# A change to a kernel

A Trainium2 kernel in Tile. Each change is traced through the code before it is run; then its result is given, and at the end why.

## The inputs

From the reference program:

~~~python
D_MODEL = 1024
BATCH = 1
SEQ = 1024
DEPTH = 1
GLA_HEADS = 4
GLA_KEY_DIM = D_MODEL // 2
GLA_VALUE_DIM = D_MODEL
GLA_HEAD_K = GLA_KEY_DIM // GLA_HEADS
GLA_HEAD_V = GLA_VALUE_DIM // GLA_HEADS
GATE_RANK = 16
GATE_NORMALIZER = 16.0
CHUNK = 64
POOL_GROUPS = 4
POOL_WIDTH = D_MODEL // 2
POOL_GROUP_W = POOL_WIDTH // POOL_GROUPS
POOL_OUT_GROUP_W = D_MODEL // POOL_GROUPS
POOL_WINDOWS = (2, 4, 8, 16)
N_BRANCHES = 2
D_FF = -(-8 * D_MODEL // (3 * 256)) * 256
IN_WIDTH = 2 * GLA_KEY_DIM + 2 * GLA_VALUE_DIM + 2 * GATE_RANK + POOL_WIDTH + N_BRANCHES * D_MODEL
EPS = 1e-6
ML_HEADS = 4
ML_QK = 64
ML_V = 128
ML_CONV = 4
ML_CHUNK = 64
MLA_HEADS = 8
MLA_NOPE = 64
MLA_ROPE = 32
MLA_V = 64
MLA_Q_RANK = 256
MLA_KV_RANK = 128
ROPE_THETA = 10000.0
Q_BLOCK = 128
D_FF_2 = 4 * D_MODEL
ML_WIDTH = ML_HEADS * ML_V
MLA_WIDTH = MLA_HEADS * MLA_V
MIX_WIDTH = ML_WIDTH + MLA_WIDTH
QK_COLS = 2 * ML_HEADS * ML_QK
GATE_COLS = 2 * ML_HEADS
_drawn_inputs = setup_inputs
def setup_inputs(seed=0):
    out = dict(first_inputs(seed))
    for name, value in second_inputs(seed + 1).items():
        if name != "x":
            out[name + "_2"] = value
    return out
def setup_inputs(seed=0):
    import zlib
    import numpy as np
    out = dict(_drawn_inputs(seed))
    spreads = {}
    factors = {'b_decay_fwd': 3.6,
     'b_decay_bwd': 3.493,
     'conv_b_2': 23.009,
     'q_norm_2': 6.955,
     'kv_norm_2': 4.3,
     'ml_head_norm_2': 8.0}
    for name, (base, spread) in spreads.items():
        noise = np.random.default_rng([zlib.crc32(name.encode()), seed]).standard_normal(out[name].shape)
        drawn = base * np.exp(spread * noise) if base else spread * noise
        out[name] = jnp.asarray(drawn.astype(out[name].dtype))
    for name, factor in factors.items():
        out[name] = (out[name] * factor).astype(out[name].dtype)
    return out
~~~

## The kernel

This version passes the check below. Parts that the changes do not touch are left out, as marked.

~~~python
from contextlib import ExitStack
import numpy as np
import concourse.bass as bass
import concourse.tile as tile
from concourse import mybir
from concourse._compat import with_exitstack
from concourse.masks import make_identity
F32 = mybir.dt.float32
F32R = mybir.dt.float32r
BF16 = mybir.dt.bfloat16
I32 = mybir.dt.int32
AF = mybir.ActivationFunctionType
ALU = mybir.AluOpType
AX = mybir.AxisListType
PSUM = bass.MemoryType.PSUM
DRAM = bass.MemoryType.DRAM
P = 128
S = 1024
D = 1024
NT = S // P
KD = D // P
HALF = 512
EPS = 1e-6
# ... lines 24 to 30 stand in the diff
FF = 2816
FF2 = 4096
@with_exitstack
def tile_blocks(ctx, tc, A, out):
    nc = tc.nc
    act, dve, pool, pe, dma = nc.scalar, nc.vector, nc.gpsimd, nc.tensor, nc.sync
    def open_pool(es, name, bufs=1, **kw):
        return es.enter_context(tc.tile_pool(name=name, bufs=bufs, reuse_waits="tile", **kw))
    uid = [0]
    def nm(base):
        uid[0] += 1
        return f"{base}{uid[0]}"
    def f(ap):
        return ap.bitcast(F32)
    const = ctx.enter_context(tc.tile_pool(name="const", bufs=1))
# ... lines 46 to 50 left out
    def open_w(nraw=0):
        es = ExitStack()
        W.update(b=open_pool(es, nm("wb")), nraw=nraw, es=es, turn=[])
    def w_either(shape, dtype, n):
        if not W["turn"]:
            W["turn"] = [0, 1, 1, 0]
        return (W["b"] if W["turn"].pop(0) else wa).tile(shape, dtype, tag="w", name=nm(n), bufs=3)
# ... lines 58 to 67 left out
    ident = const.tile([P, P], F32, name="ident")
    make_identity(nc, ident)
    mhalf = const.tile([P, 8], F32, name="mhalf")
    pool.memset(mhalf, -0.5)
    def split(hl_hi, hl_lo, src):
        act.copy(out=hl_hi, in_=src)
        dve.tensor_sub(out=hl_lo, in0=src, in1=hl_hi)
# ... lines 75 to 85 left out
    def wview(w, k0, kn, c0, cn):
        return w[k0 * P:(k0 + kn) * P, c0:c0 + cn].rearrange("(k p) n -> p k n", p=P)
# ... lines 88 to 100 left out
    def panel(src, c0):
        return load_w([wview(src, 0, KD, c0, P)], KD)
    def fm_psum(w, X, half):
        ps = psum_big("psf")
        mm3(ps, [((w[:, 0, k], w[:, 1, k]), act_k(X, k, half)) for k in range(KD)])
        return ps
    def tok_weights(src, segs, a=4, place=None):
        return [load_w([wview(src, a * kg, a, c0, cn) for c0, cn in segs], a, place) for kg in range(KD // a)]
    def tok_psum(ps, X, t, ws):
        a = KD // len(ws)
        mm3(ps, [(act_tok(X, k, t), (ws[k // a][:, 0, k % a, :], ws[k // a][:, 1, k % a, :])) for k in range(KD)])
    def rstd_of(ss, n, width, out, tmp):
        dve.tensor_scalar(out=tmp, in0=ss, scalar1=1.0 / n, scalar2=EPS, op0=ALU.mult, op1=ALU.add)
        pool.tensor_tensor(out=out, in0=tmp, in1=mhalf[:, 0:width], op=ALU.pow)
    def norm_rows(tp, x, g, dst, junk):
        st = tp.tile([P, 4], F32, tag="st", name=nm("st"), bufs=4)
        act.activation(out=junk, in_=x, func=AF.Square, accum_out=st[:, 0:1])
        rstd_of(st[:, 0:1], D, 1, st[:, 2:3], st[:, 1:2])
        dve.scalar_tensor_tensor(out=dst, in0=x, scalar=st[:, 2:3], in1=g, op0=ALU.mult, op1=ALU.mult)
    def norm_add(tp, x, g, res, cuts=1, eng=pool):
        st = tp.tile([P, 4], F32, tag="st", name=nm("st"), bufs=4)
        xg = tp.tile([P, D], F32, tag="xn", name=nm("xg"), bufs=2)
        n = D // cuts
        cc = [slice(i * n, (i + 1) * n) for i in range(cuts)]
        for i, c in enumerate(cc):
            junk = tp.tile([P, D], BF16, tag="junk", name=nm("junk"), bufs=1)
            act.activation(out=junk[:, c], in_=x[:, c], func=AF.Square, accum_out=st[:, i:i + 1])
            eng.tensor_mul(out=xg[:, c], in0=x[:, c], in1=g[:, c])
        if cuts > 1:
            dve.tensor_add(out=st[:, 0:1], in0=st[:, 0:1], in1=st[:, 1:2])
        rstd_of(st[:, 0:1], D, 1, st[:, 2:3], st[:, 3:4])
        for c in cc:
            dve.scalar_tensor_tensor(out=res[:, c], in0=xg[:, c], scalar=st[:, 2:3], in1=res[:, c], op0=ALU.mult, op1=ALU.add)
            yield c
    def to_fm(pst, tag, xn, X, t):
        half, o = t // 4, (t % 4) * P
        for g in range(2):
            ps = pst.tile([P, 4, P], F32, tag=tag, name=nm("pt"))
            for j in range(4):
                k = 4 * g + j
                pe.transpose(ps[:, j, :], xn[:, k * P:(k + 1) * P], ident)
            d = X[g][half]
            split(d[:, :, 0, o:o + P], d[:, :, 1, o:o + P], ps)
    def bcast_row(tp_, src, n, tag, bufs=1):
        t = tp_.tile([P, n], F32, tag=tag, name=nm(tag), bufs=bufs)
        dma.dma_start(out=t, in_=src.partition_broadcast(P))
# ... lines 147 to 176 left out
        dma.dma_start(out=xt, in_=x_tok[t * P:(t + 1) * P, :])
# ... lines 178 to 181 left out
    def proj_v_tile(h, ws, t):
        if t == 0:
            v_un[h] = up.tile([P, NT, 2, 256], F32R, tag="u", name=nm("v"), bufs=6)
# ... lines 185 to 194 left out
    wlr_raw = za.tile([P, KD, 32], F32, name="wlr_raw")
    wlr = za.tile([P, 2, KD, 3, 32], F32R, name="wlr")
# ... lines 197 to 200 left out
    def decay_weights():
        for i, n in enumerate(("b_decay_fwd", "b_decay_bwd")):
            dma.dma_start(out=bdec[:, i, :], in_=A[n][0].rearrange("(h p) -> p h", p=P))
        dma.dma_start(out=wlr_raw, in_=wview(w_in, 0, KD, 3072, 32))
        for i in range(3):
            act.copy(out=wlr[:, 0, :, i], in_=wlr_raw)
# ... lines 207 to 213 left out
    for t in range(NT):
        xt = xts.pop(t)
        if t + 3 < NT:
# ... lines 217 to 223 left out
        if t % 4 == 3:
            hf = t // 4
            c = slice(hf * HALF, (hf + 1) * HALF)
            ps = ps0.tile([P, 512], F32, tag="z", name=nm("pl"))
            mm3(ps[0:96], [((wlr[:, 0, k].rearrange("p a b -> p (a b)"), wlr[:, 1, k].rearrange("p a b -> p (a b)")), act_k(hT, k, hf)) for k in range(KD)])
            act.copy(out=lrT[:, c], in_=ps[0:96])
            dve.tensor_sub(out=lrT[32:64, c], in0=ps[32:64], in1=lrT[32:64, c])
    act.copy(out=wst, in_=wraw)
# ... lines 232 to 234 left out
    for h0 in range(0, GH, 2):
# ... lines 236 to 238 left out
        for i, (h, d) in enumerate(items):
            e, a = e4[:, i], a4[:, i]
            for hf in range(2):
                c = slice(hf * HALF, (hf + 1) * HALF)
                ps = ps0.tile([P, 512], F32, tag="z", name=nm("psz"))
                pe.matmul(ps, wst[:, d, h * P:(h + 1) * P], lrT[:, c], start=True, stop=True)
                act.activation(out=e[:, c], in_=ps, func=AF.Abs, bias=bdec[:, d, h:h + 1])
                dve.tensor_scalar(out=a[:, c], in0=ps, scalar1=bdec[:, d, h:h + 1], scalar2=0.0, op0=ALU.add, op1=ALU.min)
        act.activation(out=e4, in_=e4, func=AF.Exp, scale=-1.0)
        act.activation(out=e4, in_=e4, func=AF.Ln, bias=1.0)
        for i, (h, d) in enumerate(items):
            e, a = e4[:, i], a4[:, i]
            pool.tensor_sub(out=a, in0=a, in1=e)
            if d == 0:
                dve.tensor_tensor_scan(out=e, data0=cmask[:, 0:S], data1=a, initial=0.0, op0=ALU.mult, op1=ALU.add)
            else:
                dve.tensor_tensor_scan(out=e[:, ::-1], data0=cmask[:, 1:S + 1][:, ::-1], data1=a[:, ::-1], initial=0.0, op0=ALU.mult, op1=ALU.add)
            dma.dma_start(out=p_scr[d, h], in_=e)
    q_t, k_t = {}, {}
    def proj_qk(h):
        for d_, c0, tag, sc in ((q_t, 0, "q", float(P) ** -0.5), (k_t, 512, "k", 1.0)):
            w = panel(w_in, c0 + h * P)
            t = ga_.tile([P, S], F32, tag=tag, name=nm(tag), bufs=2)
            for hf in range(2):
                ps = fm_psum(w, hT, hf)
                act.activation(out=t[:, hf * HALF:(hf + 1) * HALF], in_=ps, func=AF.Copy, scale=sc)
                d_[h] = t
                yield
    def proj_head(h):
        yield from proj_qk(h)
        if h > 0:
            ws = v_weights(h)
            for t in range(NT):
                proj_v_tile(h, ws, t)
                yield
    def gate_panel(i):
# ... lines 275 to 277 left out
        for hf in range(2):
            ps = fm_psum(w, hT, hf)
            tt = ga_.tile([P, HALF], F32, tag="tg", name=nm("tg"), bufs=2)
            act.activation(out=tt, in_=ps, func=AF.Tanh, scale=0.5)
# ... lines 282 to 293 left out
        for _ in proj_head(h):
# ... lines 295 to 301 left out
        dma.dma_start(out=pv, in_=p_scr[d, h][:, c])
# ... lines 303 to 337 left out
        ps = psm.tile([P, 512], F32, tag="tr", name=nm("pk"))
# ... lines 339 to 356 left out
    def gla_group(i):
# ... lines 358 to 363 left out
        for j in ((0, 1) if d == 0 else (1, 0)):
            t = 2 * g + j
            v = v_un[h][:, t]
            S_prev, st = state.get((h, d), (None, None))
            sc = psm.tile([P, 512], F32, tag="sc", name=nm("sc"))
# ... lines 369 to 380 left out
            if d == 1:
                s_ = gp.tile([P, P], F32, tag="sb", name=nm("sb"), bufs=8)
                act.copy(out=s_[64:128], in_=sc[64:128, 0:P])
                act.copy(out=s_[0:64, 0:64], in_=sc[0:64, 128:192])
                sb[h, t] = s_
                if st is not None:
                    po = psm.tile([P, 512], F32, tag="o", name=nm("po"))
                    mm3(po[:, 0:256], [inter(qhl, j, st)])
                    o_ = gp.tile([P, 256], F32, tag="ob", name=nm("ob"), bufs=7)
                    act.copy(out=o_, in_=po[:, 0:256])
                    ob[h, t] = o_
            else:
                s_ = sb.pop((h, t))
                act.copy(out=s_[0:64, 64:128], in_=sc[0:64, 64:128])
                dve.copy_predicated(s_[0:64, 0:64], selu[0:64, 0:64], sc[0:64, 0:64])
                dve.copy_predicated(s_[64:128, 64:128], selu[64:128, 64:128], sc[64:128, 128:192])
                sh = gp.tile([P, 2, P], F32R, tag="sh", name=nm("sh"), bufs=2)
                act.copy(out=sh[:, 0], in_=s_)
                pool.tensor_sub(out=sh[:, 1], in0=s_, in1=sh[:, 0])
                po = psm.tile([P, 512], F32, tag="o", name=nm("po"))
                prs = [((sh[:, 0], sh[:, 1]), (v[:, 0], v[:, 1]))]
                if st is not None:
                    prs.insert(0, inter(qhl, j, st))
                mm3(po[:, 0:256], prs)
                gla_out(h, t, po, ob.pop((h, t), None))
    ostage = {}
    def gla_out(h, t, po, o_b):
        o_ = gp.tile([P, 256], F32, tag="on", name=nm("on"), bufs=2)
        if o_b is None:
            act.copy(out=o_, in_=po[:, 0:256])
        else:
            dve.tensor_add(out=o_, in0=po[:, 0:256], in1=o_b)
        st = gp.tile([P, 4], F32, tag="gst", name=nm("gst"), bufs=4)
        jk = gp.tile([P, 256], BF16, tag="gj", name=nm("gj"), bufs=1)
        act.activation(out=jk, in_=o_, func=AF.Square, accum_out=st[:, 0:1])
        rstd_of(st[:, 0:1], 256, 1, st[:, 2:3], st[:, 1:2])
        act.activation(out=o_, in_=o_, func=AF.Copy, scale=st[:, 2:3])
        ps = psm.tile([P, 512], F32, tag="tr", name=nm("pon"))
        for j in range(2):
            pe.transpose(ps[:, j * P:(j + 1) * P], o_[:, j * P:(j + 1) * P], ident)
# ... lines 421 to 423 left out
        act.copy(out=os_[:, :, (t % 2) * P:(t % 2 + 1) * P], in_=ps[:, 0:256].rearrange("p (j s) -> p j s", j=2))
# ... lines 425 to 427 left out
    for h in range(GH):
        if 0 < h < GH - 1:
            for _ in proj_head(h + 1):
                pass
        for _ in range(PANELS[h]):
            i = next(n_panels)
            for _ in (gate_panel(i) if i < 16 else r_panel(i - 16)):
                pass
        with tc.high_priority(offset=GLA_AHEAD):
# ... lines 437 to 439 left out
    ps2 = open_pool(ctx, "ps2", bufs=2, space=PSUM)
    def psum_y(n):
        return ps2.tile([P, 512], F32, tag="y", name=nm(n), bufs=2)
# ... lines 443 to 446 left out
    dma.dma_start(out=gn, in_=A["gla_norm"][0].rearrange("(k p) -> p k", p=P))
    dve.tensor_scalar(out=gn, in0=gn, scalar1=0.5, scalar2=None, op0=ALU.mult)
    psc = const.tile([P, 8], F32, name="psc")
    dma.dma_start(out=psc, in_=A["pool_scale"][0].rearrange("(k p) -> p k", p=P))
    edge = pp.tile([P, 4, 2, 8], F32, name="edge")
    dma.dma_start(out=edge, in_=A["pool_edge"].rearrange("g s e -> (g s e)").partition_broadcast(P))
    og = [[sbuf_u("og") for h in range(2)], [None, None]]
    wpr = pp.tile([P, 4, 256], F32, tag="pd", name="wpr", bufs=2)
    dma.dma_start(out=wpr, in_=A["w_pool_group"][0].rearrange("g k n -> k g n"))
    wpool = pp.tile([P, 2, 4, 256], F32R, name="wpool")
    split(wpool[:, 0], wpool[:, 1], wpr)
    def pool_group(g):
# ... lines 459 to 464 left out
        for hf in range(2):
            ps = fm_psum(w, hT, hf)
            act.copy(out=u[:, 8 + hf * HALF:8 + (hf + 1) * HALF], in_=ps)
        n = S + win - 1
        src, o = u, 8 - hw
        step = 1
        while step < win:
            n -= step
            dst = pp.tile([P, S + 16], F32, tag="pd", name=nm("pd"), bufs=2)
            dve.tensor_add(out=dst[:, 0:n], in0=src[:, o:o + n], in1=src[:, o + step:o + step + n])
            src, o = dst, 0
            step *= 2
        dve.tensor_mul(out=src[:, 0:8], in0=src[:, 0:8], in1=edge[:, g, 0, :])
        dve.tensor_mul(out=src[:, S - 8:S], in0=src[:, S - 8:S], in1=edge[:, g, 1, :])
        dve.scalar_tensor_tensor(out=src[:, 0:S], in0=src[:, 0:S], scalar=1.0 / win, in1=u[:, 8:8 + S], op0=ALU.mult, op1=ALU.subtract)
        pl = pp.tile([P, 2, S], F32R, tag="pl", name=nm("pl"), bufs=1)
        split(pl[:, 0], pl[:, 1], src[:, 0:S])
        return pl
    def pool_out(g, pl):
        for e in range(2):
# ... lines 485 to 487 left out
            pool.tensor_scalar(out=tb, in0=tb, scalar1=1.0, scalar2=psc[:, j:j + 1], op0=ALU.add, op1=ALU.mult)
            for hf in range(2):
                c = slice(hf * HALF, (hf + 1) * HALF)
                ps = psum_y("psp")
# ... lines 492 to 494 left out
    def gate_r(j):
        if j >= N_SR:
            w = panel(w_in, 2048 + j * P)
        on = tpp.tile([P, S], F32, tag="on", name=nm("on"), bufs=2)
        dma.dma_start(out=on, in_=on_scr[j * P:(j + 1) * P, :])
        for hf in range(2):
            c = slice(hf * HALF, (hf + 1) * HALF)
# ... lines 502 to 504 left out
            else:
                ps = fm_psum(w, hT, hf)
                act.activation(out=tt, in_=ps, func=AF.Tanh, scale=0.5)
                dve.scalar_tensor_tensor(out=tt, in0=tt, scalar=1.0, in1=ps, op0=ALU.add, op1=ALU.mult)
            dve.scalar_tensor_tensor(out=tt, in0=on[:, c], scalar=gn[:, j:j + 1], in1=tt, op0=ALU.mult, op1=ALU.mult)
# ... lines 510 to 522 left out
    for j in range(8):
        w = panel(A["w_branch_gla"][0], j * P)
        ta = tpp.tile([P, S], F32, tag="on", name=nm("ta"), bufs=2)
        dma.dma_start(out=ta, in_=ta_scr[j * P:(j + 1) * P, :])
        yb = ogp.tile([P, S], F32, tag="yb", name=nm("yb"), bufs=2)
        dma.dma_start(out=yb, in_=yb_scr[j * P:(j + 1) * P, :])
        for hf in range(2):
            c = slice(hf * HALF, (hf + 1) * HALF)
            ps = fm_psum(w, og, hf)
            dve.scalar_tensor_tensor(out=ta[:, c], in0=ta[:, c], scalar=1.0, in1=ps, op0=ALU.add, op1=ALU.mult)
            pool.tensor_add(out=ta[:, c], in0=ta[:, c], in1=yb[:, c])
            o_ = mg[j // 4][hf]
            act.activation(out=o_[:, j % 4, 0], in_=ta[:, c], func=AF.Copy, scale=0.5)
            dve.scalar_tensor_tensor(out=o_[:, j % 4, 1], in0=ta[:, c], scalar=0.5, in1=f(o_[:, j % 4, 0]), op0=ALU.mult, op1=ALU.subtract)
# ... lines 537 to 545 left out
    for t in range(NT):
        xt = xps[t // 4].tile([P, D], F32, tag="x1", name=nm("x1"), bufs=4)
        dma.dma_start(out=xt, in_=x_tok[t * P:(t + 1) * P, :])
        x1.append(xt)
    g_ffn = bcast_row(tpp, A["norm_ffn"], D, "gb")
    h2 = {}
    def out_proj(src, X, fn, last, ws=None):
# ... lines 553 to 556 left out
        for qd in range(2):
            ws = ws or tok_weights(src, [(qd * 256, 256)])
            for t in range(NT):
                quarter(qd, ws, t)
            ws = None
        wl = [tok_weights(src, [(qd * 256, 256)]) for qd in (2, 3)]
        stages = len(last)
        for t in range(NT + stages - 1):
            if t < NT:
                quarter(2, wl[0], t)
                quarter(3, wl[1], t)
            for k in range(stages):
                if 0 <= t - k < NT:
                    last[k](t - k)
    def add_x1(qd, t, ps):
        c = slice(qd * 256, (qd + 1) * 256)
        dve.tensor_add(out=x1[t][:, c], in0=x1[t][:, c], in1=ps)
    def to_blocks(xn, B, t):
        if t == 0:
            B.update(B11=sbuf_u("b11"), B21=sbuf_u("b21"))
        if t == 4:
            B.update(B22=sbuf_u("b22"), T=up.tile([P, KD, HALF], F32, tag="u", name=nm("T"), bufs=6))
        o = (t % 4) * P
        c = slice(o, o + P)
        for g in range(2):
            ps = ps2.tile([P, 4, P], F32, tag="tr", name=nm("pt"))
            for j in range(4):
                k = 4 * g + j
                pe.transpose(ps[:, j, :], xn[:, k * P:(k + 1) * P], ident)
# ... lines 586 to 596 left out
        dma.dma_start(out=x1_scr[t * P:(t + 1) * P, :], in_=x1[t])
# ... lines 598 to 600 left out
    dma.dma_start(out=ropec, in_=A["rope_c"])
    posi = tpp.tile([P, S], I32, tag="cy", name="posi", bufs=2)
    dma.dma_start(out=posi, in_=A["positions_2"].partition_broadcast(P))
# ... lines 604 to 606 left out
    dve.tensor_scalar(out=ang, in0=ang, scalar1=ropec[:, 0:1], scalar2=None, op0=ALU.mult)
# ... lines 608 to 615 left out
    for big in (4096.0, 1.0):
        ph = 0.0 if big > 1 else ropec[:, 1:2]
        dve.tensor_scalar(out=nn, in0=ang, scalar1=1.0 / (two_pi * big), scalar2=ph, op0=ALU.mult, op1=ALU.add)
        dve.tensor_scalar(out=nn, in0=nn, scalar1=MAGIC, scalar2=None, op0=ALU.add)
        dve.tensor_scalar(out=nn, in0=nn, scalar1=MAGIC, scalar2=None, op0=ALU.subtract)
        for c_ in (cw1, cw2, cw3):
            dve.scalar_tensor_tensor(out=ang, in0=nn, scalar=-c_ * big, in1=ang, op0=ALU.mult, op1=ALU.add)
# ... lines 623 to 625 left out
    dve.tensor_scalar(out=ang, in0=ang, scalar1=ropec[:, 3:4], scalar2=None, op0=ALU.mult)
    dve.memset(ang[0:64], 1.0)
    dma.dma_start(out=rope_scr, in_=ang)
    out_proj(A["w_out"][0], mg, add_x1, (norm_x1, lambda t: to_blocks(xns.pop(t), h2, t)), ws_out)
    tp.close()
    PRE = 4
    UNITS = (("P1", "P2"), ("P5", "P6"), ("P3", "P7"), ("P4",))
    def wide_in(src, cols, B, consume, side):
        es = ExitStack()
        fa = open_pool(es, nm("fa"), side=side)
        fi = open_pool(es, nm("fi"))
        fi4 = open_pool(es, nm("fi4"), side="right")
        raws, ts, X = {}, {}, {}
        def tmp(tag, bufs):
            return (fa if tag == "t" else fi).tile([P, HALF], F32, tag=tag, name=nm(tag), bufs=bufs)
# ... lines 641 to 647 stand in the diff
            for T, k in ((T1, 0), (T2, 4)):
                for j in range(4):
                    c = slice(j * P, (j + 1) * P)
                    split(T[:, :, 0, c], T[:, :, 1, c], Tf[:, k:k + 4, c])
            T3 = fi4.tile([P, 4, 2, HALF], F32R, name=nm("T3"))
            t4s = []
            for j in range(4):
                c = slice(j * P, (j + 1) * P)
                t3 = fi.tile([P, 4, P], F32, tag="c", name=nm("tf"), bufs=4)
                t4 = fi.tile([P, 4, P], F32, tag="g", name=nm("tf"), bufs=8)
                pool.tensor_sub(out=t3, in0=Tf[:, 4:8, c], in1=b11[:, :, 0, c])
                dve.tensor_sub(out=t3, in0=t3, in1=b11[:, :, 1, c])
                split(T3[:, :, 0, c], T3[:, :, 1, c], t3)
                pool.tensor_sub(out=t4, in0=b21[:, :, 0, c], in1=Tf[:, 4:8, c])
                dve.tensor_add(out=t4, in0=t4, in1=b21[:, :, 1, c])
                t4s.append(t4)
            T4 = sbuf_u("T4")
            for j in range(4):
                c = slice(j * P, (j + 1) * P)
                split(T4[:, :, 0, c], T4[:, :, 1, c], t4s[j])
            X.update(P1=b11, P2=b21, P3=b22, P4=T4, P5=T1, P6=T2, P7=T3)
        sums = {}
        def operands(i, u):
            raw = raws[i]
            a11, a12, a21, a22 = (raw[:, 4 * k:4 * k + 4, m * P:(m + 1) * P] for m, k in ((0, 0), (0, 1), (1, 0), (1, 1)))
            n = 4 * len(UNITS[u])
            if u in (1, 2):
                v = fi.tile([P, KD, P], F32, tag="s", name=nm("s"), bufs=2)
# ... lines 676 to 679 left out
                else:
                    pool.tensor_sub(out=v[:, 0:4], in0=a12, in1=sums.pop(i)[:, 4:8])
# ... lines 682 to 684 left out
            W["turn"] = [(i + u + (u > 0 and i < PRE)) % 2]
# ... lines 686 to 688 left out
        def product(i, p, w, e):
# ... lines 690 to 693 left out
            if p == "P1" or p == "P5":
                t = ts[p, i] = tmp("t", 7)
                act.copy(out=t, in_=ps)
# ... lines 697 to 722 left out
        seq = [(i, 0) for i in range(PRE)] + [(i, u) for i in range(len(cols)) for u in range(4) if u or i >= PRE]
        ops = {}
        LEAD = 2
        for n in range(len(seq) + LEAD):
            if n == PRE:
                combos()
            if n < len(seq):
                i, u = seq[n]
                if i not in raws:
                    load(i)
                if u == 2 and i + 1 < len(cols) and i + 1 not in raws:
                    load(i + 1)
                ops[i, u] = operands(i, u)
            if n >= LEAD:
                i, u = seq[n - LEAD]
                w = ops.pop((i, u))
# ... lines 739 to 771 left out
    def ffn_in(i, m, hf, c, tmp):
        if i % 2 == 0:
            g_ = tmp("g", 8)
            act.activation(out=g_, in_=c, func=AF.Tanh, scale=0.5)
            dve.scalar_tensor_tensor(out=g_, in0=g_, scalar=1.0, in1=c, op0=ALU.add, op1=ALU.mult)
            gts_[m, hf] = g_
        else:
            g_ = gts_.pop((m, hf))
            dve.scalar_tensor_tensor(out=g_, in0=g_, scalar=0.5, in1=c, op0=ALU.mult, op1=ALU.mult)
            spill_hidden(f_scr, fl_scr, FF // 256, i // 2, m, hf, g_, blocks_.setdefault(i // 2, {}), tmp)
    wide_in(A["w_ffn_in"][0], [c0 + 256 * i for i in range(FF // 256) for c0 in (0, FF)], h2, ffn_in, "left")
    def wide_out(src, scr, last_scr, n_tiles, groups, turns, init, tail):
        eo, el = ExitStack(), ExitStack()
        accb = open_pool(eo, nm("accb"), side="right")
        XB = accb.tile([P, 4, D], F32, name=nm("XB"))
        acc = open_pool(eo, nm("acc"), side="right")
        XA = acc.tile([P, 4, D], F32, name=nm("XA"))
        accl = open_pool(el, nm("accl"), side="right")
        a7 = accl.tile([P, 4, HALF], F32, name=nm("a7"))
        lo_, hi_ = slice(0, HALF), slice(HALF, D)
# ... lines 792 to 795 left out
        def rows(j, n, e):
            t = raw_tile([P, n, D], F32, "or")
            dma.dma_start(out=t, in_=src[2 * j * P:2 * (j + n) * P, :].rearrange("(k e p) n -> e p k n", e=2, p=P)[e])
            return t
        G = {}
        def operand(gi, p, si):
# ... lines 802 to 809 left out
            if gi == 0 and p in ("P1", "P5"):
                if si == 0:
                    W["turn"] = list(turns[0][p])
                    G["a", p] = factor(j, sum(groups[0]), lambda s_: raw_tile(s_, F32, "ar"))
                o_ = j - subs[gi][0][0]
                a = G["a", p][:, o_:o_ + q]
            else:
                a = factor(j, q, lambda s_: accl.tile(s_, F32, tag="ar", name=nm("ar"), bufs=4))
# ... lines 818 to 843 left out
        def product(gi, p, si, w):
            q = subs[gi][si][1]
            end = si == len(subs[gi]) - 1
            if si == 0:
                open_ps["now"] = [psum_big("pw") if banks[0] % 2 == 0 else psum_y("pw") if t % 2 else
                                  ps2.tile([P, 512], F32, tag="tr", name=nm("pw"), bufs=2) for t in range(4)]
                banks[0] += 1
            for t in range(4):
                c = slice(t * P, (t + 1) * P)
# ... lines 853 to 861 left out
                with tc.high_priority(offset=OUT_AHEAD):
                    if gi == 0 and not (init is not None and p in ("P2", "P3", "P4")):
                        act.copy(out=d, in_=ps)
# ... lines 865 to 868 left out
        def final(j):
# ... lines 870 to 877 left out
            else:
# ... lines 879 to 881 left out
                dma.dma_start(out=r, in_=src[(kf + 2 * j) * P:(kf + 2 * j + 2) * P, :].rearrange("(k p) n -> p k n", p=P))
# ... lines 883 to 889 left out
        for n in range(len(prep)):
            if n == 2 and init is not None:
# ... lines 892 to 894 left out
            if prep[n][0] is None:
# ... lines 896 to 902 left out
            if 0 <= n - LEAD < len(seq):
                product(*seq[n - LEAD], ops.pop(seq[n - LEAD]))
        x22 = []
        if init is not None:
# ... lines 907 to 909 left out
        for n in range(len(prep) - LEAD, len(seq)):
            product(*seq[n], ops.pop(seq[n]))
        for t in range(4):
            a2, a3, a4, a5 = XA[:, t, lo_], XA[:, t, hi_], XB[:, t, lo_], XB[:, t, hi_]
            pool.tensor_add(out=a2, in0=a2, in1=a1[:, t])
# ... lines 915 to 920 left out
            if init is not None:
# ... lines 922 to 924 left out
        for t in range(NT):
            x = (XA, XB)[t // 4][:, t % 4]
            o = slice((t % 4) * P, (t % 4 + 1) * P)
            for e in range(2):
                c = slice(e * HALF, (e + 1) * HALF)
                ps = psum_y("py")
# ... lines 931 to 937 left out
    def ffn_tail():
        es1 = ExitStack()
        fp = open_pool(es1, "fp", side="right")
        g_fin = bcast_row(fp, A["norm_final"].unsqueeze(0), D, "gb", 2)
        g_pre = bcast_row(fp, A["norm_pre_mix_2"], D, "gb", 2)
        def ffn_last(t, x1):
# ... lines 944 to 950 left out
            to_fm(ps2, "tr", x1, aT, t)
# ... lines 952 to 961 left out
    dma.dma_start(out=bg, in_=A["b_gates_2"].partition_broadcast(P))
    gts = vpl.tile([P, NT, 8], F32, name="gts")
    qn_b = bcast_row(c2, A["q_norm_2"], 256, "qnb")
    kvn_b = bcast_row(c2, A["kv_norm_2"], 128, "kvnb")
    def small_norm(src, n, g, dst):
        jk = c2.tile([P, 256], BF16, tag="sj", name=nm("sj"), bufs=1)
        st = c2.tile([P, 4], F32, tag="st", name=nm("st"), bufs=4)
        act.activation(out=jk[:, 0:n], in_=src, func=AF.Square, accum_out=st[:, 0:1])
        rstd_of(st[:, 0:1], n, 1, st[:, 2:3], st[:, 1:2])
        dve.scalar_tensor_tensor(out=dst, in0=src, scalar=st[:, 2:3], in1=g, op0=ALU.mult, op1=ALU.mult)
    def fn_gates(t, ps):
# ... lines 973 to 976 left out
        act.copy(out=cn[:, 128:192], in_=ps[:, 136:200])
        dma.dma_start(out=cn_scr[t * P:(t + 1) * P, 256:448], in_=cn)
    va = []
    for t in range(NT):
        v_ = vpl.tile([P, 4, 130], F32, tag="va", name=nm("va"), bufs=8)
        pool.memset(v_[:, :, 128:130], 1.0)
        va.append(v_)
    def fn_v(e, t, ps):
        act.copy(out=va[t][:, 2 * e:2 * e + 2, 0:128], in_=ps[:, 0:256].rearrange("p (h d) -> p h d", h=2))
    ws = tok_weights(w_in2, [(512, 256), (1536, 8), (1800, 128), (1928, 32), (1944, 16), (1928, 16)], 2)
    for t in range(NT):
# ... lines 988 to 991 left out
    logf = vpl.tile([P, NT, 4], F32, name="logf")
    lg2 = vpl.tile([P, NT, 4], F32, name="lg2")
    act.activation(out=logf, in_=gts[:, :, 4:8], func=AF.Abs)
    act.activation(out=logf, in_=logf, func=AF.Exp, scale=-1.0)
# ... lines 996 to 1003 left out
    cols = vpl.tile([P, NT, 20], F32, name="cols")
    mprev = m0
    for t in range(NT):
        pt = ps2.tile([P, 512], F32, tag="tr", name=nm("pg"))
        pe.transpose(pt[0:4, 0:P], gts[:, t, 0:4], ident)
        pe.transpose(pt[0:4, P:2 * P], logf[:, t, :], ident)
# ... lines 1010 to 1012 left out
        dve.tensor_tensor_scan(out=b_, data0=ro[:, 0, :], data1=pt[0:4, P:2 * P], initial=0.0, op0=ALU.mult, op1=ALU.add)
# ... lines 1014 to 1016 left out
        dve.tensor_scalar(out=rw[:, 2, :], in0=M_, scalar1=-1.0, scalar2=mprev, op0=ALU.mult, op1=ALU.add)
        dve.tensor_scalar(out=rw[:, 3, :], in0=rw[:, 0, :], scalar1=M_[:, P - 1:P], scalar2=None, op0=ALU.subtract)
        mprev = rw[:, 1, P - 1:P]
        pc = ps2.tile([P, 512], F32, tag="tr", name=nm("pc"))
        for i in range(5):
            pe.transpose(pc[:, 4 * i:4 * i + 4], rw[:, i, :], ident[0:4, 0:4])
        dve.tensor_copy(out=cols[:, t, :], in_=pc[:, 0:20])
    act.activation(out=cols[:, :, 4:8], in_=cols[:, :, 4:8], func=AF.Exp, scale=-1.0)
    act.activation(out=cols[:, :, 12:16], in_=cols[:, :, 12:16], func=AF.Exp)
# ... lines 1026 to 1028 left out
        dma.dma_start(out=cw_t[:, :, i], in_=A["conv_w_2"][0, i].rearrange("(j p) -> p j", p=P))
    dma.dma_start(out=cb_t, in_=A["conv_b_2"][0].rearrange("(j p) -> p j", p=P))
    mqk = up.tile([P, 2, 2, S], F32, tag="u", name="mqk", bufs=6)
    for j in range(4):
# ... lines 1033 to 1038 left out
        for hf in range(2):
            ps = fm_psum(w, aT, hf)
            act.copy(out=xpd[:, 3 + hf * HALF:3 + (hf + 1) * HALF], in_=ps)
        y_ = cp.tile([P, S], F32, tag="cy", name=nm("cy"), bufs=1)
        dve.tensor_scalar(out=y_, in0=xpd[:, 3:3 + S], scalar1=cw_t[:, j, 3:4], scalar2=cb_t[:, j:j + 1], op0=ALU.mult, op1=ALU.add)
        for i in range(3):
            dve.scalar_tensor_tensor(out=y_, in0=xpd[:, i:i + S], scalar=cw_t[:, j, i:i + 1], in1=y_, op0=ALU.mult, op1=ALU.add)
        z_ = xpd[:, 0:S]
        act.activation(out=z_, in_=y_, func=AF.Tanh, scale=0.5)
        dve.scalar_tensor_tensor(out=z_, in0=z_, scalar=1.0, in1=y_, op0=ALU.add, op1=ALU.mult)
        act.activation(out=mqk[:, j // 2, j % 2], in_=z_, func=AF.Copy, scale=0.5 if j < 2 else 0.0625)
    for t in range(NT):
# ... lines 1051 to 1054 left out
    mla = open_pool(ml, "mla", side="right")
    W["es"].close()
    open_w(2)
    at = ExitStack()
    ap0 = open_pool(at, "ap0")
    mlp_ = open_pool(ml, "mlp", side="right")
    hnb = bcast_row(mla, A["ml_head_norm_2"], 512, "hnb")
    dve.tensor_scalar(out=hnb, in0=hnb, scalar1=0.5, scalar2=None, op0=ALU.mult)
# ... lines 1063 to 1066 left out
    def fill_cq():
        ws = fill_weights(1544)
        for t in range(NT):
# ... lines 1070 to 1075 left out
    def fill_gate(e):
        ws = fill_weights(1024 + 256 * e)
        for t in range(NT):
# ... lines 1079 to 1081 left out
            act.activation(out=to, in_=ps[:, 0:256], func=AF.Tanh, scale=0.5)
# ... lines 1083 to 1085 left out
    dma.dma_start(out=rt, in_=rope_scr)
    dup = ap0.tile([P, P], F32, name="dup")
    dma.dma_start(out=dup, in_=A["dup_c"])
    at_t = {}
    def att_latents():
# ... lines 1091 to 1096 left out
        dma.dma_start(out=wkr, in_=A["w_ukv_2"][0].rearrange("p (h x d) -> p h x d", h=8, x=2))
        for x_ in range(2):
            act.copy(out=wkv[:, 0, x_], in_=wkr[:, :, x_, :])
            dve.tensor_sub(out=wkv[:, 1, x_], in0=wkr[:, :, x_, :], in1=wkv[:, 0, x_])
        for t in range(NT):
            c = slice(t * P, (t + 1) * P)
# ... lines 1103 to 1108 left out
            for i, o in enumerate((0, 128, 256, 320)):
                pe.transpose(pt[:, i, :], cn[:, o:o + P], ident)
            act.copy(out=ckT[:, 0, c], in_=pt[:, 2, :])
            dve.tensor_sub(out=ckT[:, 1, c], in0=pt[:, 2, :], in1=ckT[:, 0, c])
            dve.tensor_mul(out=krp[64:128, t % 2 * P:(t % 2 + 1) * P], in0=pt[64:128, 3, :], in1=rt[64:128, c])
            act.copy(out=cqT[:, :, 0, c], in_=pt[:, 0:2, :])
            dve.tensor_sub(out=cqT[:, :, 1, c], in0=pt[:, 0:2, :], in1=cqT[:, :, 0, c])
            if t % 2 == 1:
                c = slice((t - 1) * P, (t + 1) * P)
                ps = psum_big("pkr")[:, 0:256]
                pe.matmul(ps, dup[64:128], krp[64:128], start=True, stop=True)
                act.copy(out=kT3[64:128, 0, c], in_=ps[64:128])
                dve.tensor_sub(out=kT3[64:128, 1, c], in0=ps[64:128], in1=kT3[64:128, 0, c])
            yield
    def att_values():
        ckT, kT3, wkv = (at_t[n] for n in ("ckT", "kT3", "wkv"))
        kT2 = up.tile([P, 2, 2, S], F32R, tag="u", name="kT2", bufs=6)
        Vt = [up.tile([P, 4, 2, HALF], F32R, tag="u", name=nm("Vt"), bufs=6) for _ in range(2)]
        at_t.update(kT2=kT2, Vt=Vt)
        for i in range(2):
            for hf in range(2):
                c = slice(hf * HALF, (hf + 1) * HALF)
                pool.tensor_copy(out=kT2[64:128, i, :, c], in_=kT3[64:128, :, c])
        for t in range(NT):
            c = slice(t * P, (t + 1) * P)
            ps = psum_big("pv")
            mm3(ps, [((ckT[:, 0, c], ckT[:, 1, c]), (wkv[:, 0, 1].rearrange("p h d -> p (h d)"), wkv[:, 1, 1].rearrange("p h d -> p (h d)")))])
            vt = Vt[t // 4].rearrange("p t l n -> p t (l n)")[:, t % 4, :].rearrange("p (a e l d) -> p a e l d", a=4, e=2, l=2)
            ps4 = ps.rearrange("p (a e d) -> p a e d", a=4, e=2)
            for e in range(2):
                act.copy(out=vt[:, :, e, e, :], in_=ps4[:, :, e, :])
                dve.tensor_sub(out=vt[:, :, e, 1 - e, :], in0=ps4[:, :, e, :], in1=vt[:, :, e, e, :])
            yield
    def all_units():
        yield from fill_cq()
        lat = att_latents()
        for _ in fill_gate(0):
            yield
            next(lat)
        yield from fill_gate(1)
# ... lines 1149 to 1203 stand in the diff
                pe.matmul(kv[:, 0:260], kw[:, h0:h0 + 2].rearrange("p a b -> p (a b)"), va[t][:, h0:h0 + 2].rearrange("p a b -> p (a b)"), start=True, stop=True)
                for h2_ in range(2):
                    r = slice(64 * h2_, 64 * h2_ + 64)
                    if C_ is None:
# ... lines 1208 to 1221 stand in the diff
        dve.tensor_mul(out=st[:, 8:12], in0=st[:, 8:12], in1=st[:, 4:8])
        rstd_of(st[:, 8:12], 128, 4, st[:, 12:16], st[:, 4:8])
# ... lines 1224 to 1238 stand in the diff
    fw.close()
    ap_ = open_pool(at, "ap", side="right")
    apb = open_pool(at, "apb", side="right")
    maskb = ap_.tile([P, P], BF16, name="maskb")
    idb = ap_.tile([P, P], BF16, name="idb")
    pool.memset(maskb, 0.0)
    pool.affine_select(out=maskb, in_=maskb, pattern=[[-1, P]], compare_op=ALU.is_ge, fill=-1e30, base=0, channel_multiplier=1)
    dve.tensor_copy(out=idb, in_=ident)
    cqT, ckT, kT2, wkv, Vt = (at_t[n] for n in ("cqT", "ckT", "kT2", "wkv", "Vt"))
    def V(t, h):
        return Vt[t // 4].rearrange("p t l n -> p t (l n)")[:, t % 4, h * P:(h + 1) * P]
    for h in range(2):
        mixT[1][h] = sbuf_u("mixT")
    asc = 96.0 ** -0.5
    wq3 = A["w_uq_2"][0].rearrange("(k p) n -> p k n", p=P)
    def att_q(h):
# ... lines 1255 to 1258 left out
        act.activation(out=wq[:, 0], in_=wr, func=AF.Copy, scale=asc)
        dve.scalar_tensor_tensor(out=wq[:, 1], in0=wr, scalar=asc, in1=f(wq[:, 0]), op0=ALU.mult, op1=ALU.subtract)
        qT = ap_.tile([P, 2, S], F32R, tag="qT", name=nm("qT"), bufs=2)
        for hf in range(2):
            c = slice(hf * HALF, (hf + 1) * HALF)
            ps = psum_y("pq")
# ... lines 1265 to 1267 left out
            act.copy(out=qT[:, 0, c], in_=qf)
            pool.tensor_sub(out=qT[:, 1, c], in0=qf, in1=qT[:, 0, c])
        return qT
    def att_rows(qT, kT, t, sums, pr):
        n = (t + 1) * P
        c = slice(t * P, (t + 1) * P)
        st = ap_.tile([P, 2], F32, tag="ast", name=nm("ast"), bufs=4)
        pcs = []
        for i, k0 in enumerate(range(0, n, HALF)):
# ... lines 1277 to 1284 left out
            dve.tensor_reduce(out=st[:, i:i + 1], in_=ps[:, 0:kn], axis=AX.X, op=ALU.max, negate=True)
            pcs.append((ps, k0, kn))
        if len(pcs) > 1:
            dve.tensor_tensor(out=st[:, 0:1], in0=st[:, 0:1], in1=st[:, 1:2], op=ALU.min)
        for i, (ps, k0, kn) in enumerate(pcs):
            act.activation(out=pr[:, k0:k0 + kn], in_=ps[:, 0:kn], func=AF.Exp, bias=st[:, 0:1], accum_out=sums[:, t, i:i + 1])
    kTs = [at_t["kT3"], kT2[:, 0], kT2[:, 1]]
    def att_keys(hp):
        for hf in range(2):
            c = slice(hf * HALF, (hf + 1) * HALF)
            ps = psum_y("pkn")
            mm3(ps, [((wkv[:, 0, 0, 2 * hp:2 * hp + 2].rearrange("p h d -> p (h d)"), wkv[:, 1, 0, 2 * hp:2 * hp + 2].rearrange("p h d -> p (h d)")), (ckT[:, 0, c], ckT[:, 1, c]))])
            for i in range(2):
                pi = ps[64 * i:64 * i + 64]
                kT = kTs[(2 * hp + i) % 3]
                act.copy(out=kT[0:64, 0, c], in_=pi)
                dve.tensor_sub(out=kT[0:64, 1, c], in0=pi, in1=kT[0:64, 0, c])
    qTs, sums_, hvs, prs_, PTs = {}, {}, {}, {}, {}
    def att_head(h):
        if h == 0:
            qTs[h] = att_q(h)
        if h % 2 == 0:
            att_keys(h // 2)
            sums_[h // 2] = apb.tile([P, 2, NT, 2], F32, tag="sums", name=nm("sums"), bufs=2)
# ... lines 1309 to 1315 left out
    def att_b(h, t):
        b = t // 2
        if t % 2 == 0:
            PTs[h, b] = [apb.tile([P, 4, 2, 256], F32R, tag="PT", name=nm("PT"), bufs=3) for _ in range(1 + b // 2)]
        PT, pr = PTs[h, b], prs_.pop((h, t))
        o = (t % 2) * P
        for g in range((t + 4) // 4):
            m = min(4, t + 1 - 4 * g)
            pt = ps2.tile([P, 4, P], F32, tag="tr", name=nm("ppt"))
            for j in range(m):
                pe.transpose(pt[:, j, :], pr[:, (4 * g + j) * P:(4 * g + j + 1) * P], ident)
            act.copy(out=PT[g][:, 0:m, 0, o:o + P], in_=pt[:, 0:m])
            dve.tensor_sub(out=PT[g][:, 0:m, 1, o:o + P], in0=pt[:, 0:m], in1=PT[g][:, 0:m, 0, o:o + P])
    def att_c(h, b):
        PT = PTs.pop((h, b))
# ... lines 1331 to 1334 left out
        po = psum_y("ppv")
# ... lines 1336 to 1340 left out
        r, r2 = slice(64 * e, 64 * e + 64), slice(64 - 64 * e, 128 - 64 * e)
        c = slice(b * 256, (b + 1) * 256)
        act.copy(out=hv[r, c], in_=po[r2, 0:256])
        dve.tensor_add(out=hv[r, c], in0=po[r, 0:256], in1=hv[r, c])
    Rs = {}
    def att_recip(hp, t0, tn):
# ... lines 1347 to 1350 left out
        pt = ps2.tile([P, 4, P], F32, tag="tr", name=nm("prs"))
        pe.transpose(pt[0:2 * tn, 0, :], rs.rearrange("p e t -> p (e t)"), ident)
        rr = apb.tile([2 * tn, P], F32, tag="rr", name=nm("rr"), bufs=2)
        act.copy(out=rr, in_=pt[0:2 * tn, 0, :])
        c = slice(t0 * P, (t0 + tn) * P)
# ... lines 1356 to 1359 left out
        for e in range(2):
            dma.dma_start(out=Rs[hp][64 * e:64 * e + 64, c], in_=r_scr[hp, e:e + 1, c].broadcast_to([64, tn * P]))
    def att_norm(hp, hf):
        hv, R = hvs[hp], Rs[hp]
        c = slice(hf * HALF, (hf + 1) * HALF)
        pool.tensor_mul(out=hv[:, c], in0=hv[:, c], in1=R[:, c])
        d_ = mixT[1][hf]
        act.copy(out=d_[:, hp, 0], in_=hv[:, c])
# ... lines 1368 to 1373 left out
    def mix_h(t):
# ... lines 1375 to 1379 left out
        pt = psum_y("pmt").rearrange("p (a b) -> p a b", a=4)
        for h in range(4):
            pe.transpose(pt[:, h, :], hm[:, 0, h * P:(h + 1) * P], ident)
# ... lines 1383 to 1386 left out
    rows = [(h, t) for h in range(8) for t in range(NT)]
# ... lines 1388 to 1424 left out
    y = [yps[t // 4].tile([P, D], F32, tag="y", name=nm("y"), bufs=4) for t in range(NT)]
# ... lines 1426 to 1428 left out
    def put_mix(qd, t, ps):
        act.copy(out=y[t][:, qd * 256:(qd + 1) * 256], in_=ps)
    x3s = {}
    def norm_mix(t):
        x2 = tpp.tile([P, D], F32, tag="xr", name=nm("xr"), bufs=3)
        dma.dma_start(out=x2, in_=x2_scr[t * P:(t + 1) * P, :])
        for _ in norm_add(tpp, y[t], g_pm, x2):
            pass
        dma.dma_start(out=x3_scr[t * P:(t + 1) * P, :], in_=x2)
        x3s[t] = x2
    def norm_mlp(t):
        norm_rows(tpp, x3s.pop(t), g_pl, y[t], y[t])
# ... lines 1441 to 1449 left out
    def mlp_tail():
# ... lines 1451 to 1453 left out
        def mlp_last(t, y):
            x3 = fp.tile([P, D], F32, tag="x3", name=nm("x3"), bufs=2)
            dma.dma_start(out=x3, in_=x3_scr[t * P:(t + 1) * P, :])
            end = t == NT - 1
# ... lines 1458 to 1507 left out
~~~

## The check

Each version is built for the chip and then run in the instruction-level simulator with its race detector on. The run must end, and the outputs must be finite and agree with the reference within bounds. A version can fail by a data race, a semaphore race, a deadlock, NaN or inf, wrong values, a read of memory that it has not written, or a refusal by the build. The simulator fills memory that was never written with NaN and refuses most reads of bytes that still belong to an earlier tile. Tile gives a tile its slot at its first write; tiles of one tag take their slots in the order in which the code first writes them, while other ready work may be reordered; a deadlock over slots is found when the kernel is built. The race detector takes semaphore waits and drains, with what follows from them, as order. Queue order serves between TensorE's matmuls and transposes, except in the row-tile case below; on another engine it does not order a compute instruction's write after an earlier compute instruction's read, whatever the distance. It also counts as data races, when nothing orders them, two engines on one PSUM bank and 32-partition quadrant, reads included; two matmuls from different row tiles of one tiling mode into one bank and quadrant; and two Pool instructions in which different Q7 cores both read or both write the same 16 partitions, the cores being counted from each operand's start partition. A wait on an engine's compute instruction covers its earlier compute instructions. Most reads of SBUF or PSUM bytes last written under another tensor's name are refused, padding included.

## Change 1, to the kernel above

~~~diff
--- before.py
+++ after.py
@@ -24,7 +24,6 @@
 GH = 4
 PANELS = (4, 3, 3, 8)
 GLA_AHEAD = 800
-ML_AHEAD = 400
 OUT_AHEAD = 300
 FW = 3
 N_SR = sum(PANELS) - 16
@@ -641,7 +640,7 @@
         def load(i):
             W["turn"] = [i % 2]
             raws[i] = raw_tile([P, KD, 256], F32, "raw")
-            dma.dma_start(out=raws[i], in_=wview(src, 0, KD, cols[i], 256))
+            (dma if i < PRE else act).dma_start(out=raws[i], in_=wview(src, 0, KD, cols[i], 256))
         def combos():
             b11, b21, b22, Tf = B["B11"], B["B21"], B["B22"], B["T"]
             T1, T2 = sbuf_u("T1"), sbuf_u("T2")
@@ -1149,55 +1148,44 @@
         next(lat, None)
         yield from att_values()
     units = all_units()
-    per_chunk = [8, 8, 6, 3, 2, 2, 2, 2]
     mixT = [[None, None], [None, None]]
-    C_ = None
     mq, mk = mqk[:, 0], mqk[:, 1]
-    def ml_chunk(t, C_):
+    mbs, wbs, kws, Cs = {}, {}, {}, {-1: None}
+    def ml_rows(t):
         c = slice(t * P, (t + 1) * P)
-        mb = mla.tile([P, 4, P], F32, tag="mb", name=nm("mb"), bufs=2)
+        mb = mbs[t] = mla.tile([P, 4, P], F32, tag="mb", name=nm("mb"), bufs=3)
         pm = psum_big("pmr")
         for h in range(4):
             pe.matmul(pm[:, h * P:(h + 1) * P], cols[:, t, 16 + h:17 + h].broadcast_to([P, P]), ident, start=True, stop=True)
-        wb = mla.tile([P, 2, P], F32, tag="wb", name=nm("wb"), bufs=2)
         pw_ = psum_big("pwr")
-        for j in range(2):
-            for e in range(2):
-                h = 2 * j + e
-                pe.matmul(pw_[64 * e:64 * e + 64, j * P:(j + 1) * P], cols[:, t, 8 + h:9 + h].broadcast_to([P, 64]), ident, start=True, stop=True)
-        act.activation(out=wb, in_=pw_[:, 0:256].rearrange("p (a s) -> p a s", a=2), func=AF.Exp)
+        for h in range(4):
+            pe.matmul(pw_[64 * (h % 2):64 * (h % 2) + 64, h // 2 * P:(h // 2 + 1) * P], cols[:, t, 8 + h:9 + h].broadcast_to([P, 64]), ident, start=True, stop=True)
+        if t < NT - 1:
+            for p2 in range(2):
+                pe.transpose(pw_[:, (2 + p2) * P:(3 + p2) * P], mk[:, p2, c], ident)
         for h in range(4):
             dve.tensor_scalar(out=mb[:, h, :], in0=pm[:, h * P:(h + 1) * P], scalar1=cols[:, t, h:h + 1], scalar2=0.0, op0=ALU.subtract, op1=ALU.max)
         act.activation(out=mb, in_=mb, func=AF.Exp, scale=-1.0)
         pool.tensor_mul(out=mb, in0=mb, in1=selm.unsqueeze(1).broadcast_to([P, 4, P]))
-        mb4 = mb.rearrange("p (a b) s -> p a b s", b=2)
-        for b2 in range(2):
-            sc = psum_y("msc")
-            r = slice(64 * b2, 64 * b2 + 64)
-            for j in range(2):
-                pe.matmul(sc[:, j * P:(j + 1) * P], mk[r, j, c], mq[r, j, c], start=True, stop=True)
-            dve.tensor_mul(out=mb4[:, :, b2, :], in0=sc[:, 0:256].rearrange("p (h s) -> p h s", h=2), in1=mb4[:, :, b2, :])
+        wb = wbs[t] = mla.tile([P, 2, P], F32, tag="wb", name=nm("wb"), bufs=2)
+        act.activation(out=wb, in_=pw_[:, 0:256].rearrange("p (a s) -> p a s", a=2), func=AF.Exp)
+        if t < NT - 1:
+            kw = kws[t] = mla.tile([P, 4, 64], F32, tag="kw", name=nm("mkw"), bufs=2)
+            dve.tensor_tensor(out=kw, in0=pw_[:, 256:512].rearrange("p (h d) -> p h d", h=4), in1=cols[:, t, 12:16].unsqueeze(2).broadcast_to([P, 4, 64]), op=ALU.mult)
+    def ml_scores(t):
+        c = slice(t * P, (t + 1) * P)
+        mb, wb, C_ = mbs[t], wbs.pop(t), Cs[t - 1]
+        sc = psum_y("msc")
+        for h in range(4):
+            r = slice(64 * (h % 2), 64 * (h % 2) + 64)
+            pe.matmul(sc[:, h * P:(h + 1) * P], mk[r, h // 2, c], mq[r, h // 2, c], start=True, stop=True)
+        dve.tensor_mul(out=mb, in0=sc.rearrange("p (h s) -> p h s", h=4), in1=mb)
         if C_ is not None:
-            qw = mlp_.tile([P, 2, P], F32, tag="qw", name=nm("mqw"), bufs=2)
+            qw = qws[t] = mlp_.tile([P, 2, P], F32, tag="qw", name=nm("mqw"), bufs=2)
             pool.tensor_mul(out=qw, in0=mq[:, :, c], in1=wb)
-        nums = []
-        for h2_ in range(2):
-            nu = ps2.tile([P, 512], F32, tag="tr", name=nm("mnu"), bufs=2)
-            for p2 in range(2):
-                r = slice(64 * h2_, 64 * h2_ + 64)
-                o = nu[:, p2 * 130:p2 * 130 + 130]
-                pe.matmul(o, mb4[:, p2, h2_, :], va[t][:, 2 * p2 + h2_], start=True, stop=C_ is None)
-                if C_ is not None:
-                    pe.matmul(o, qw[r, p2], C_[r, p2], start=False, stop=True)
-            nums.append(nu)
         if t < NT - 1:
-            kp = psum_y("mkp")
-            for p2 in range(2):
-                pe.transpose(kp[:, p2 * P:(p2 + 1) * P], mk[:, p2, c], ident)
-            kw = mla.tile([P, 4, 64], F32, tag="kw", name=nm("mkw"), bufs=2)
-            for h in range(4):
-                act.activation(out=kw[:, h], in_=kp[:, h * 64:(h + 1) * 64], func=AF.Copy, scale=cols[:, t, 12 + h:13 + h])
-            Cn = mla.tile([P, 2, 130], F32, tag="C", name=nm("mC"), bufs=2)
+            kw = kws.pop(t)
+            Cn = Cs[t] = mla.tile([P, 2, 130], F32, tag="C", name=nm("mC"), bufs=3)
             for p2 in range(2):
                 kv = psum_y("mkv")
                 h0 = 2 * p2
@@ -1208,14 +1196,25 @@
                         act.copy(out=Cn[r, p2], in_=kv[r, h2_ * 130:h2_ * 130 + 130])
                     else:
                         dve.scalar_tensor_tensor(out=Cn[r, p2], in0=C_[r, p2], scalar=wb[r, p2, P - 1:P], in1=kv[r, h2_ * 130:h2_ * 130 + 130], op0=ALU.mult, op1=ALU.add)
-            C_ = Cn
+    qws = {}
+    def ml_out(t):
+        mb, C_, qw = mbs.pop(t), Cs.pop(t - 1), qws.pop(t, None)
+        nums = mlp_.tile([P, 4, 130], F32, tag="nu", name=nm("nu"), bufs=2)
+        for p2 in range(2):
+            nu = ps2.tile([P, 512], F32, tag="tr", name=nm("mnu"), bufs=2)
+            for h2_ in range(2):
+                r = slice(64 * h2_, 64 * h2_ + 64)
+                h = 2 * p2 + h2_
+                o = nu[:, h2_ * 130:h2_ * 130 + 130]
+                pe.matmul(o, mb[:, h, :], va[t][:, h], start=True, stop=C_ is None)
+                if C_ is not None:
+                    pe.matmul(o, qw[r, p2], C_[r, p2], start=False, stop=True)
+            act.copy(out=nums[:, 2 * p2:2 * p2 + 2], in_=nu[:, 0:260].rearrange("p (h e) -> p h e", h=2))
         st = mlp_.tile([P, 16], F32, tag="mst", name=nm("mst"), bufs=2)
         jk = mlp_.tile([P, P], BF16, tag="mj", name=nm("mj"), bufs=1)
-        for b2 in range(2):
-            n3 = nums[b2][:, 0:260].rearrange("p (h e) -> p h e", h=2)
-            act.activation(out=st[:, b2:b2 + 3:2], in_=n3[:, :, 128], func=AF.Abs)
-            for a2 in range(2):
-                act.activation(out=jk, in_=n3[:, a2, 0:128], func=AF.Square, accum_out=st[:, 4 + 2 * a2 + b2:5 + 2 * a2 + b2])
+        act.activation(out=st[:, 0:4], in_=nums[:, :, 128], func=AF.Abs)
+        for h in range(4):
+            act.activation(out=jk, in_=nums[:, h, 0:128], func=AF.Square, accum_out=st[:, 4 + h:5 + h])
         dve.tensor_max(st[:, 0:4], st[:, 0:4], cols[:, t, 4:8])
         dve.reciprocal(out=st[:, 0:4], in_=st[:, 0:4])
         dve.tensor_mul(out=st[:, 8:12], in0=st[:, 0:4], in1=st[:, 0:4])
@@ -1224,15 +1223,14 @@
         dve.tensor_mul(out=st[:, 8:12], in0=st[:, 12:16], in1=st[:, 0:4])
         hn = mlp_.tile([P, 512], F32, tag="hn", name=nm("hn"), bufs=1)
         for h in range(4):
-            dve.scalar_tensor_tensor(out=hn[:, h * P:(h + 1) * P], in0=nums[h % 2][:, (h // 2) * 130:(h // 2) * 130 + 128],
+            dve.scalar_tensor_tensor(out=hn[:, h * P:(h + 1) * P], in0=nums[:, h, 0:128],
                                      scalar=st[:, 8 + h:9 + h], in1=hnb[:, h * P:(h + 1) * P], op0=ALU.mult, op1=ALU.mult)
         dma.dma_start(out=h_scr[t * P:(t + 1) * P, :], in_=hn)
-        return C_
-    for t in range(NT):
-        for _ in range(per_chunk[t]):
+    for s_ in range(NT + 2):
+        for part, t in ((ml_out, s_ - 2), (ml_scores, s_ - 1), (ml_rows, s_)):
+            if 0 <= t < NT:
+                part(t)
             next(units, None)
-        with tc.high_priority(offset=ML_AHEAD):
-            C_ = ml_chunk(t, C_)
     for _ in units:
         pass
     ml.close()
~~~

### Trace

1. The diff, hunk by hunk.
- Hunk 1: drops `ML_AHEAD`.
- Hunk 2: `load(i)` issues the `raws[i]` DMA from `act` for `i >= PRE` (4), and from `dma` below that.
- Hunk 3: `per_chunk` goes, and `ml_chunk` becomes `ml_rows` and `ml_scores`. `mb` goes from bufs 2 to 3 and `C` from 2 to 3. The key transposes move from `psum_y("mkp")` into `pw_[:, 256:512]`. `kw` is written by one DVE op. The scores use one `psum_y("msc")` tile in place of two.
- Hunk 4: `ml_out` is new. The `nu` tiles (tag `tr`) are split by `p2`, not `h2_`. A new SBUF tile `nums` (`[P,4,130]`, tag `nu`, bufs 2) is added, and the statistics read it.
- Hunk 5: `hn` reads `nums`. A skewed loop over `s_` runs 10 trips, and `high_priority` is removed.

2. Hunks 1 and 2. `ML_AHEAD` had its one printed use in the block that hunk 5 removes. The weight load is a plain copy into an F32 tile, and ACT is a legal issuer for it. Its readers depend on the same tile as before, so Tile gives them waits on the DMA. The body of `raw_tile` is left out, and the slot order there is not judged.

3. Python order of the new loop. At `s_=0`, only `ml_rows(0)` runs. At `s_=1`, `ml_scores(0)` pops `wbs[0]` and `kws[0]`, reads `Cs[-1]=None` and sets `Cs[0]`. At `s_=2`, `ml_out(0)` pops `Cs[-1]`, and `ml_scores(1)` reads `Cs[0]`. At `s_=3`, `ml_out(1)` pops `Cs[0]`, after its use. At `s_=8`, `ml_scores(7)` reads `Cs[6]` and skips `kw`. At `s_=9`, `ml_out(7)` pops `Cs[6]`. `qws = {}` is bound before the loop calls anything. Every key exists when it is needed.

4. SBUF slots. Can a write wait on a reader traced after it?
- `mb`: `ml_rows(s)` writes while `mb[s-1]` is live, and `mb[s-2]` was read earlier in the trip. Three slots suffice.
- `wb` and `kw`: written in trip `s` and read in trip `s+1` before the next write, so two suffice.
- `C`: `Cs[t]` is written in trip `t+1` from `Cs[t-1]`, while `Cs[t-2]` was last read by `ml_out(t-1)` earlier in that trip. Three cover it.
- `qw[t]`: read in trip `t+2`, before `qw[t+1]` is written in that trip.
No cycle forms on these tags. Every PSUM tile in the three parts is read within the part that writes it.

5. Space. Growth per partition is `mb` 2048 B, `C` 1040 B and `nums` 2 × 2080 = 4160 B, about 7 KiB. Some of the other tiles live at this point are in lines left out, so the total cannot be formed. A refusal for space is neither shown nor excluded.

6. `ml_rows`, bank `pw_`. Are all the bytes that are read written first? `h=0` writes partitions 0:64, columns 0:128. `h=1` writes 64:128, 0:128. `h=2` and `h=3` do the same at columns 128:256. That matches the old `h = 2*j + e`. The transposes fill columns 256:384 and 384:512 for `t < 7`, and `kw` reads them under the same condition. All these PE operands start at partition 0 with 128 rows, so there is one row tile. Each matmul has `start=True` and nothing accumulates, so cleared bits do no harm. The ACT `Exp` and the DVE `tensor_tensor` both read `pw_`, and Tile serializes two engines on one bank within a tile. The DVE op takes one PSUM input and one SBUF input, which is legal. Column `h*64` of the transposed region is head `h`, scaled by `cols[:, t, 12+h]` as before.

7. `ml_scores`, bank `sc`. The old code took a fresh `psum_y("msc")` per `b2`, so each tile saw one value of `r`. The new line is `pe.matmul(sc[:, h * P:(h + 1) * P], mk[r, h // 2, c], mq[r, h // 2, c], start=True, stop=True)`, with `sc` taken once. By hand, for `t=0`:
- `h=0`: operands on partitions 0:64, output columns 0:128.
- `h=1`: operands on 64:128, output columns 128:256.
- `h=2`: operands on 0:64, output columns 256:384.
- `h=3`: operands on 64:128, output columns 384:512.
`sc` is 512 fp32 columns, one 2 KiB bank, and every output spans partitions 0:128, all four quadrants.

8. Do these four matmuls come from different row tiles? The Trainium skill, "TensorE: Matmul & The Clock Gate", states that the row position follows from where `lhsT` and `rhs` start in SBUF, and that small-K matmuls in distinct row groups run concurrently. All four have K=64 and M=128, so they share one tiling mode. `h=0` sits at row 0 and `h=1` at row 64. The Trainium skill, "PSUM — Partial Sum Buffer", states that different row tiles cannot access one bank at the same time, that software must synchronize them, and that such a pair raised the collision error when measured.

9. Does anything order `h=0` before `h=1`? They are neighbours in the trace on PE. The columns are disjoint, so no data dependency joins them, and Tile gives two TensorE instructions queue order only, which the check does not accept across row tiles. A wait on another engine would need an instruction there that follows `h=0` and precedes `h=1`. The only reader of `sc` is `dve.tensor_mul(out=mb, in0=sc..., in1=mb)`, after all four. The inputs `mk` and `mq` were finished before the loop. The old per-`b2` tile was the separation, and hunk 3 removes it. This is a bank conflict at `s_=1`, `t=0`.

10. `ml_out`, bank `nu`. For `t=0`, `C_` is None, and both matmuls use 128 rows. For `t=1`, `p2=0`, the order is: full matmul into columns 0:130, `qw[0:64]` accumulating there, full matmul into 130:260, `qw[64:128]` accumulating there. The second `start=True` comes after the first group has ended, so the sums hold. The two K=64 matmuls now share a bank from rows 0 and 64, where the old code kept one `h2_` per tile. A full-array matmul lies between them, and the Trainium skill does not say whether that separates them. This is a second possible conflict, first at `s_=3`.

11. Values. `mb[:, h]` with `h = 2*p2 + h2_` equals the old `mb4[:, p2, h2_]`, and score block `h` uses the old head mapping. `act.copy` writes `nums[:, 0:2]` and `nums[:, 2:4]` before any read. `st[:, 0:4]` and `st[:, 4+h]` keep head order.

12. Units. `next(units, None)` stands outside the `if`, so it is called 30 times in the loop against 33 before. `for _ in units` drains the rest. Parts of the unit bodies are left out.

13. Ranking. A refusal for space would come first, but the printed lines do not show one. The conflict of steps 7 to 9 is present on every schedule, since no wait can join those matmuls, and it is met in `ml_scores(0)`. The `nu` pairing of step 10 is later and less certain. The forecast is a data race on the `msc` bank.

Verdict before the run: it fails with a data race (chance of passing: 6 in 100).

### Result

The version failed with a data race.

~~~text
PsumBankConflict: PSUM bank conflict (core 0): PE WRITE(msc2390_14431) and the earlier PE WRITE(msc2390_14431) both use PSUM bank 4, partitions 0-31, and nothing orders them: the earlier instruction is PE instruction #8239 and engine PE is only synchronized with PE instructions through #8184. PSUM collision: two Tensor Engine matmuls from different row tiles (stationary operands at SBUF partitions 0 and 64, tiling mode 64x128) write the same PSUM bank quadrant (partitions 0-127 and 0-127) without ordering. The PE array runs different row tiles of one tiling mode concurrently; on trn2 this is NRT error 1004 (PSUM_COLLISION) at 4 or more fp32 columns per matmul and silently wrong sums at 1-2 columns.
Prior Instruction I-14432 :  PE Matmult out=[dt.float32@msc2390_14431_set:[[512, 128], [1, 128]]] in=[dt.float32@mqk_13755_set:[[4096, 64], [1, 128]], dt.float32@mqk_13755_set+2048:[[4096, 64], [1, 128]]] start_tensor_calc=True stop_tensor_calc=True tile_size=(64, 128) tile_position=(0, 0) 
Current Instruction I-14433 :  PE Matmult out=[dt.float32@msc2390_14431_set+128:[[512, 128], [1, 128]]] in=[dt.float32@mqk_13755_set+262144:[[4096, 64], [1, 128]], dt.float32@mqk_13755_set+264192:[[4096, 64], [1, 128]]] start_tensor_calc=True stop_tensor_calc=True tile_size=(64, 128) tile_position=(64, 0) 
~~~

## Trying a fix

Steps 7 to 9 found this fault: PE #8239, I-14432 and I-14433 write `msc2390_14431` in bank 4 from row tiles 0 and 64, mode 64x128. A repair needs one bank per row half; step 10's `nu` pairing mixes the same halves and is mended too.

~~~diff
--- before.py
+++ after.py
@@ -1176,9 +1176,11 @@
         c = slice(t * P, (t + 1) * P)
         mb, wb, C_ = mbs[t], wbs.pop(t), Cs[t - 1]
-        sc = psum_y("msc")
-        for h in range(4):
-            r = slice(64 * (h % 2), 64 * (h % 2) + 64)
-            pe.matmul(sc[:, h * P:(h + 1) * P], mk[r, h // 2, c], mq[r, h // 2, c], start=True, stop=True)
-        dve.tensor_mul(out=mb, in0=sc.rearrange("p (h s) -> p h s", h=4), in1=mb)
+        mb4 = mb.rearrange("p (a b) s -> p a b s", b=2)
+        for b2 in range(2):
+            sc = psum_y("msc")
+            r = slice(64 * b2, 64 * b2 + 64)
+            for j in range(2):
+                pe.matmul(sc[:, j * P:(j + 1) * P], mk[r, j, c], mq[r, j, c], start=True, stop=True)
+            dve.tensor_mul(out=mb4[:, :, b2, :], in0=sc[:, 0:256].rearrange("p (h s) -> p h s", h=2), in1=mb4[:, :, b2, :])
         if C_ is not None:
             qw = qws[t] = mlp_.tile([P, 2, P], F32, tag="qw", name=nm("mqw"), bufs=2)
@@ -1201,14 +1203,14 @@
         mb, C_, qw = mbs.pop(t), Cs.pop(t - 1), qws.pop(t, None)
         nums = mlp_.tile([P, 4, 130], F32, tag="nu", name=nm("nu"), bufs=2)
-        for p2 in range(2):
+        for h2_ in range(2):
             nu = ps2.tile([P, 512], F32, tag="tr", name=nm("mnu"), bufs=2)
-            for h2_ in range(2):
-                r = slice(64 * h2_, 64 * h2_ + 64)
+            r = slice(64 * h2_, 64 * h2_ + 64)
+            for p2 in range(2):
                 h = 2 * p2 + h2_
-                o = nu[:, h2_ * 130:h2_ * 130 + 130]
+                o = nu[:, p2 * 130:p2 * 130 + 130]
                 pe.matmul(o, mb[:, h, :], va[t][:, h], start=True, stop=C_ is None)
                 if C_ is not None:
                     pe.matmul(o, qw[r, p2], C_[r, p2], start=False, stop=True)
-            act.copy(out=nums[:, 2 * p2:2 * p2 + 2], in_=nu[:, 0:260].rearrange("p (h e) -> p h e", h=2))
+            act.copy(out=nums[:, h2_:h2_ + 3:2], in_=nu[:, 0:260].rearrange("p (h e) -> p h e", h=2))
         st = mlp_.tile([P, 16], F32, tag="mst", name=nm("mst"), bufs=2)
         jk = mlp_.tile([P, P], BF16, tag="mj", name=nm("mj"), bufs=1)
~~~

Each `msc` and `nu` tile now receives 64-row matmuls from one row half only, and reuse of a slot waits for its reader. Heads keep their places: `mb4` splits by parity, and `nums[:, h2_:h2_ + 3:2]` takes heads 0 and 2, then 1 and 3. No SBUF is added, and every PSUM tile is still read within its part. The remaining risk is a fault later in the skewed loop or a slot order changed by the extra `y` tile. Chance of passing: 87 in 100.

The patched version passed the check.

The run confirms that the patched version passes the check; it was not run on a chip. The `msc` hunk cures the reported conflict and gives up the single score tile and its one `dve.tensor_mul`. One bank per row half is not the only repair: a real wait between the two halves would also order them. The `nu` hunks were not tested alone, so that the shared `nu` bank would have failed is not proven. The skewed loop, the `nums` tile and the single `kw` op stay.

## Why change 1 failed

The Trainium skill, "PSUM — Partial Sum Buffer", gives the rule that decides the case: different row tiles may not use one bank at once, and software must keep them apart. Before the change, a fresh `psum_y("msc")` for each `b2` held one row half, and a reused slot waited for its earlier reader.

A chip would be harmed too: each matmul writes 128 fp32 columns, above the 4 at which the page reports error 1004.

The trace in hindsight. Steps 7 to 9 decided it, and they hold. Step 6 also holds for `pw_`: its operands start at partition 0, so it has one row tile. Step 13 claims too much with "on every schedule" and "no wait can join those matmuls". Nothing in the code of `ml_scores` requires a wait there, but other ready work placed between the matmuls could bring one. The message shows only that the schedule that was built has none: PE is synchronized through #8184, and the earlier matmul is #8239.

The result settles step 5: the build found space. Step 10's second conflict stays unproven, since the failing run stopped before it and the patched version splits its `nu` tiles by `h2_`. Steps 2, 5 and 12 touched left-out lines and drew no verdict from them.

To carry over. When a change merges matmuls with fewer than 128 contraction rows into one PSUM tile, check the start partition of each matmul's operands. Matmuls from different row tiles of one tiling mode that would write one bank and 32-partition quadrant need separate banks, a real wait or an explicit drain between them, even where their columns are disjoint.
